# A change to a kernel

A Trainium2 kernel in Tile. Each change is traced through the code before it is run; then its result is given, and at the end why.

## The inputs

From the reference program:

~~~python
D_MODEL = 1024
BATCH = 1
SEQ = 1024
DEPTH = 1
DEC_BATCH = 8
DEC_SEQ = 4
PAST_LEN = 2048
PAGE_SIZE = 128
HEAD_DIM = 64
MIX_WIDTH = D_MODEL
ATT_WIDTH = MIX_WIDTH // 2
CONV_DIM = MIX_WIDTH - ATT_WIDTH
N_Q_HEADS = ATT_WIDTH // HEAD_DIM
N_KV_HEADS = 2
GQA_GROUP = N_Q_HEADS // N_KV_HEADS
CONV_GROUPS = CONV_DIM // HEAD_DIM
CONV_WIDTH = 3
WINDOW = 128
BLOCK = 128
N_BUCKETS = 32
MAX_DISTANCE = 128
D_FF = 2816
D_PLE = 256
RMS_EPS = 1e-6
IN_COLS = ATT_WIDTH + 2 * N_KV_HEADS * HEAD_DIM + 3 * CONV_DIM
NEG_INF = -1e30
kernel_name = "hybrid_swa_shortconv_macaron_decoder_step"
_drawn_inputs = setup_inputs
def setup_inputs(seed: int = 0) -> dict:
    key = jax.random.key(seed)
    ks = jax.random.split(key, 32)
    f32 = jnp.float32
    def nrm(k, shape, scale):
        return jax.random.normal(k, shape, f32) * scale
    def gain(k, shape):
        return 1.0 + 0.05 * jax.random.normal(k, shape, f32)
    win = min(WINDOW, PAST_LEN)
    D = D_MODEL
    return {
        "x_prompt": nrm(ks[0], (BATCH, SEQ, D), 1.0),
        "x_sample": nrm(ks[1], (DEC_BATCH, DEC_SEQ, D), 1.0),
        "p_prompt": nrm(ks[2], (DEPTH, BATCH, SEQ, D_PLE), 1.0),
        "p_sample": nrm(ks[3], (DEPTH, DEC_BATCH, DEC_SEQ, D_PLE), 1.0),
        "cache_k": nrm(ks[4], (DEPTH, DEC_BATCH, win, N_KV_HEADS, HEAD_DIM), 1.0),
        "cache_v": nrm(ks[5], (DEPTH, DEC_BATCH, win, N_KV_HEADS, HEAD_DIM), 1.0),
        "state_conv": nrm(ks[6], (DEPTH, DEC_BATCH, CONV_WIDTH - 1, CONV_DIM), 1.0),
        "rel_bias": nrm(ks[7], (N_BUCKETS, N_Q_HEADS), 0.5),
        "g_ffn1": gain(ks[8], (DEPTH, D)),
        "w1_gate": nrm(ks[9], (DEPTH, D, D_FF), D ** -0.5),
        "w1_up": nrm(ks[10], (DEPTH, D, D_FF), D ** -0.5),
        "w1_down": nrm(ks[11], (DEPTH, D_FF, D), D_FF ** -0.5),
        "g_mix": gain(ks[12], (DEPTH, D)),
        "w_in": nrm(ks[13], (DEPTH, D, IN_COLS), D ** -0.5),
        "q_norm": gain(ks[14], (DEPTH, HEAD_DIM)),
        "k_norm": gain(ks[15], (DEPTH, HEAD_DIM)),
        "sinks": nrm(ks[16], (DEPTH, N_Q_HEADS), 1.0),
        "w_conv": nrm(ks[17], (DEPTH, CONV_WIDTH, CONV_DIM), CONV_WIDTH ** -0.5),
        "w_out": nrm(ks[18], (DEPTH, MIX_WIDTH, D), MIX_WIDTH ** -0.5),
        "g_ffn2": gain(ks[19], (DEPTH, D)),
        "w2_gate": nrm(ks[20], (DEPTH, D, D_FF), D ** -0.5),
        "w2_up": nrm(ks[21], (DEPTH, D, D_FF), D ** -0.5),
        "w2_down": nrm(ks[22], (DEPTH, D_FF, D), D_FF ** -0.5),
        "g_ple": gain(ks[23], (DEPTH, D)),
        "w_ple_gate": nrm(ks[24], (DEPTH, D, D), D ** -0.5),
        "w_ple_proj": nrm(ks[25], (DEPTH, D_PLE, D), D_PLE ** -0.5),
    }
def setup_inputs(seed=0):
    import zlib
    import numpy as np
    out = dict(_drawn_inputs(seed))
    spreads = {}
    factors = {'q_norm': 8.0, 'sinks': 8.0, 'g_ffn2': 3.669, 'g_ple': 7.761}
    for name, (base, spread) in spreads.items():
        noise = np.random.default_rng([zlib.crc32(name.encode()), seed]).standard_normal(out[name].shape)
        drawn = base * np.exp(spread * noise) if base else spread * noise
        out[name] = __import__('jax').numpy.asarray(drawn.astype(out[name].dtype))
    for name, factor in factors.items():
        out[name] = (out[name] * factor).astype(out[name].dtype)
    return out
~~~

## The kernel

This version passes the check below. Parts that the changes do not touch are left out, as marked.

~~~python
from contextlib import ExitStack
import concourse.bass as bass
import concourse.tile as tile
from concourse import mybir
from concourse._compat import with_exitstack
F32 = mybir.dt.float32
F32R = mybir.dt.float32r
I32 = mybir.dt.int32
AF = mybir.ActivationFunctionType
ALU = mybir.AluOpType
AX = mybir.AxisListType
P = 128
D = 1024
KT = 8
SEQ = 1024
NS = 32
NT = 1056
NB = 8
FF = 22
EPS = 1e-6
NEG = -1e30
CS = [0, 384, 768]
CW = [384, 384, 288]
CT = [3, 3, 3]
# ... lines 25 to 31 stand in the diff
WC = 32
GQ, GK = 44, 45
SK, SKS = 46, 54
BD = 56
BO = 64
NVEC = 66
HALF = [slice(0, 64), slice(64, 128)]
ARENA = 49152
OPAT = [
    {1: 8448, 2: 10560, 3: 12672, 5: 14784, 6: 16896, 7: 19008, 4: 21120, 0: 35776},
    {1: 23232, 2: 25344, 3: 27456, 0: 29568, 4: 29568, 7: 35776},
]
# ... lines 44 to 57 stand in the diff
URAW = [42560, 43584]
URAW2 = [6144, 7168]
MIXAT = [0, 3072, 42560]
SLOT = [21504 + 1056 * i for i in range(9)] + [46720, 47776]
WOUT2 = [21504 + 2048 * i for i in range(4)]
@with_exitstack
def tile_decoder_layer(
    ctx, tc, xT, peT, vecs, ident_d, table, onehot, w1gu, w1d, win, wout, w2gu, w2d, wpp, wpg,
    kcT, vc, stT, yT, kwpT, vwp, cvp, kwsT, vws, cvs,
):
# ... lines 68 to 71 left out
    small = ctx.enter_context(tc.tile_pool(name="small", bufs=2))
    dram = ctx.enter_context(tc.tile_pool(name="dram", bufs=1, space=bass.MemoryType.DRAM))
# ... lines 74 to 77 left out
    def at(name, o, n, dt=F32, rows=P):
        assert o + n <= ARENA
        key = (name, o, n)
        if key not in placed:
            placed[key] = nc.alloc_sbuf_tensor_at(f"{name}_a{o}", [P, n], dt, offset=base + 4 * o).ap()
        return placed[key][:rows]
    xr = at("x", 0, KT * NT).rearrange("p (k t) -> p k t", k=KT)
    X = [xr[:, k] for k in range(KT)]
# ... lines 86 to 93 left out
    def psb(pool=None):
        return (pool or mm).tile([P, 512], F32, name="ps", tag="ps")
    now = [0]
# ... lines 97 to 106 left out
        while flag not in flags:
# ... lines 108 to 110 left out
    st = {"dma": 0, "split": 0, "done": 0, "end": 0}
# ... lines 112 to 120 left out
    def split_one():
        i = st["split"]
        pump_dma()
        raw = raws.pop(i)
        hi = at("whi", unit_at(i), 1024, F32R)
        lo = at("wlo", unit_at(i) + 1024, 1024, F32R)
        nc.scalar.copy(out=hi, in_=raw)
# ... lines 128 to 136 left out
        while i not in parts:
# ... lines 138 to 140 left out
    def wdone(i):
        assert i == st["done"], (i, st)
        parts.pop(i)
        st["done"] += 1
    def tick(split=True):
        now[0] += 1
        if split and can_split():
            split_one()
        while queue and min(queue)[0] <= now[0]:
            run_first()
    def drain():
        while queue:
            run_first()
    UNIT = {}
    def add_units(name, ap, n):
        UNIT[name] = len(units)
        for i in range(n):
            units.append(ap[i])
    add_units("win", win, 18)
    add_units("wout", wout, 8)
    add_units("wpg", wpg, 8)
# ... lines 162 to 168 stand in the diff
    ones = const.tile([P, 1], F32, name="ones")
    nc.vector.memset(ones, 1.0)
    nc.scalar.dma_start(out=vec, in_=vecs)
    nc.scalar.dma_start(out=ident, in_=ident_d)
    warm = wtile("warm", shape=[P, P])
    nc.vector.memset(warm, 0.0)
    wps = psb(sm)
    for _ in range(12):
        nc.tensor.matmul(wps[:, :P], lhsT=warm, rhs=warm, start=True, stop=True)
    xnh, xnl = [None] * 3, [None] * 3
    accs = [None] * 3
    rbs = {}
    def rsqrt_chain(*parts):
# ... lines 182 to 186 left out
        for _ in range(3):
# ... lines 188 to 194 left out
        rsqrt_chain((ms, y, small.tile([P, n], F32, name="nt", tag=f"nt{n}", bufs=1 if n > 6 else 2)))
    def tiles_of(c):
        return [(i, i * P, min(P, CW[c] - i * P)) for i in range(CT[c])]
    def cols(c):
# ... lines 199 to 205 stand in the diff
            sq = wtile("sq")
            nc.scalar.activation(out=sq[:, :W], in_=X[k][:, cols(c)], func=AF.Square)
            nc.gpsimd.tensor_tensor(out=accs[c], in0=accs[c], in1=sq[:, :W], op=ALU.add)
    def xn_tiles(c):
        W = CW[c]
# ... lines 211 to 217 stand in the diff
        nc.vector.scalar_tensor_tensor(out=xnl[c][k], in0=X[k][:, cols(c)], scalar=gc, in1=xnh[c][k].bitcast(F32), op0=ALU.mult, op1=ALU.subtract)
    def rb_of(name, s):
        if name not in rbs:
            rbs[name] = slot(s, [P, NT], F32, "rb")
        return rbs[name]
    def norm_r(c, name, s, d=2):
        W = CW[c]
        def stat():
            p2 = psb(sm)
            ms = small.tile([P, 3], F32, name="pms", tag="pms")
            r = small.tile([P, 3], F32, name="pr", tag="pr")
            nc.vector.memset(ms, 1.0)
            for i, o, n in tiles_of(c):
                nc.tensor.matmul(p2[:n, i:i + 1], lhsT=accs[c][:, o:o + n], rhs=ones, start=True, stop=True)
            nf = 3 if c < 2 else 2
            nc.vector.tensor_scalar(out=ms[:, :nf], in0=p2[:, :nf], scalar1=1.0 / D, scalar2=EPS, op0=ALU.mult, op1=ALU.add)
            if nf < 3:
                nc.vector.tensor_scalar(out=ms[:NS, 2:3], in0=p2[:NS, 2:3], scalar1=1.0 / D, scalar2=EPS, op0=ALU.mult, op1=ALU.add)
            small_chain(ms, r, 3)
            p3 = psb(sm)
            for i, o, n in tiles_of(c):
                nc.tensor.matmul(p3[:, o:o + n], lhsT=r[:n, i:i + 1].broadcast_to([n, P]), rhs=ident[:n, :n], start=True, stop=True)
            nc.scalar.copy(out=rb_of(name, s)[:, cols(c)], in_=p3[:, :W])
            flags.add((name, c))
        after(d, stat)
# ... lines 243 to 259 stand in the diff
    def split(hi, lo, src, neg=False):
        if neg:
            nc.scalar.activation(out=hi, in_=src, func=AF.Identity, scale=-1.0)
            nc.vector.scalar_tensor_tensor(out=lo, in0=src, scalar=-1.0, in1=hi.bitcast(F32), op0=ALU.mult, op1=ALU.subtract)
        else:
            nc.scalar.copy(out=hi, in_=src)
            nc.vector.tensor_tensor(out=lo, in0=src, in1=hi.bitcast(F32), op=ALU.subtract)
    wn_ = [0]
    def wload(gu, j):
        r = []
        for i in range(4):
            t = at("wr", WRAW + 512 * (wn_[0] % 6), 512)
            wn_[0] += 1
            nc.sync.dma_start(out=t, in_=gu[j, i])
            r.append(t)
        return r
    def whl(base):
        return at("wh", base, 512, F32R), at("wl", base + 512, 512, F32R)
    class Weights:
        def __init__(self, gu, j):
            r = wload(gu, j)
            s = [at("ws", WS + 512 * i, 512) for i in range(4)]
            add = nc.gpsimd.tensor_tensor
            add(out=s[0], in0=r[2], in1=r[3], op=ALU.add)
            add(out=s[1], in0=s[0], in1=r[0], op=ALU.add)
            add(out=s[2], in0=r[0], in1=r[2], op=ALU.add)
            add(out=s[3], in0=s[1], in1=r[1], op=ALU.add)
            self.of = {1: r[0], 2: r[1], 3: s[3], 4: r[3], 5: s[0], 6: s[1], 7: s[2]}
            self.w = {}
        def split(self, o):
            self.w[o] = whl(WAT[o])
            split(self.w[o][0], self.w[o][1], self.of[o])
        def __getitem__(self, o):
            return self.w[o]
    def lead_weights(gu, j):
        r = wload(gu, j)
        places = [WAT[6], WAT[7], WAT[3], WS] if j % 2 else [WAT[1], WAT[2], WAT[5], WAT[4]]
        w = []
        for i in range(4):
            w.append(whl(places[i]))
            nc.scalar.copy(out=w[i][0], in_=r[i])
            nc.vector.tensor_tensor(out=w[i][1], in0=r[i], in1=w[i][0].bitcast(F32), op=ALU.subtract)
# ... lines 302 to 309 stand in the diff
    def op_pair(c, o, part, kp):
        return op_t(c, o, part, kp).rearrange("p (k t) -> p k t", k=2)
    def op_k(c, o, part, k):
        return op_t(c, o, part, k // 2)[:, HH * (k % 2):HH * (k % 2 + 1)]
# ... lines 314 to 319 stand in the diff
                ks = slice(k * P, (k + 1) * P)
                last = k == 3
                bh, bl = op_k(self.ch, o, 0, k), op_k(self.ch, o, 1, k)
                nc.tensor.matmul(ps[:, :HH], lhsT=wh[:, ks], rhs=bh, start=(start and k == 0), stop=False, skip_group_check=True)
                nc.tensor.matmul(ps[:, :HH], lhsT=wl[:, ks], rhs=bh, start=False, stop=False, skip_group_check=True)
                nc.tensor.matmul(ps[:, :HH], lhsT=wh[:, ks], rhs=bl, start=False, stop=last, skip_group_check=True)
        def step(self, o):
            if o == 1:
                self.b = psb()
            elif o == 5:
                self.c = psb()
            elif o == 2:
                self.a = psb()
            ps = self.b if o in (1, 6, 7, 4) else self.c if o in (5, 3) else self.a
            self.product(o, ps, o in (1, 5, 2))
# ... lines 335 to 340 stand in the diff
                of.step(o)
    gn = [0]
    def g_tile():
# ... lines 344 to 359 stand in the diff
            nc.scalar.activation(out=th, in_=g, func=AF.Tanh, scale=0.5)
            nc.vector.scalar_tensor_tensor(out=g, in0=th, scalar=1.0, in1=g, op0=ALU.add, op1=ALU.mult)
        def out1(self):
            nc.scalar.copy(out=self.g[:, 0], in_=self.b[:, :HH])
        def out5(self):
            pass
        def out2(self):
            nc.vector.tensor_tensor(out=self.g[:, 0], in0=self.a[:, :HH], in1=self.g[:, 0], op=ALU.add)
            self.silu(0)
        def out6(self):
            nc.scalar.copy(out=self.g[:, 1], in_=self.b[:, :HH])
        def out7(self):
            self.u = wtile("u", shape=[P, HH])
            nc.vector.tensor_copy(out=self.u, in_=self.c[:, :HH])
            nc.vector.scalar_tensor_tensor(out=self.u, in0=self.b[:, :HH], scalar=-1.0, in1=self.u, op0=ALU.mult, op1=ALU.subtract)
        def out3(self):
            nc.vector.tensor_tensor(out=self.g[:, 1], in0=self.c[:, :HH], in1=self.g[:, 1], op=ALU.add)
            self.silu(1)
# ... lines 378 to 384 stand in the diff
            blocks = [(w[2 * row], (1, 0)[h]), (w[2 * row + 1], (2, 3)[h])]
            for bi, ((wh, wl), o) in enumerate(blocks):
                for k in range(4):
                    ks = slice(k * P, (k + 1) * P)
                    bh, bl = op_k(c, o, 0, k), op_k(c, o, 1, k)
                    first, last = bi == 0 and k == 0, bi == 1 and k == 3
                    nc.tensor.matmul(ps[:, :HH], lhsT=wh[:, ks], rhs=bh, start=first, stop=False)
                    nc.tensor.matmul(ps[:, :HH], lhsT=wl[:, ks], rhs=bh, start=False, stop=False)
                    nc.tensor.matmul(ps[:, :HH], lhsT=wh[:, ks], rhs=bl, start=False, stop=last)
            return ps
        for h in range(2):
            ps = halfmm(0, h)
            th = th_tile()
            nc.scalar.activation(out=th, in_=ps[:, :HH], func=AF.Tanh, scale=0.5)
            nc.vector.scalar_tensor_tensor(out=g[:, h], in0=th, scalar=1.0, in1=ps[:, :HH], op0=ALU.add, op1=ALU.mult)
            yield
        for h in range(2):
            ps = halfmm(1, h)
            nc.vector.tensor_tensor(out=g[:, h], in0=ps[:, :HH], in1=g[:, h], op=ALU.mult)
# ... lines 404 to 422 left out
    def n_stat(c):
# ... lines 424 to 428 left out
        rows = [(0, P), (P, P), (2 * P, HH - 2 * P)]
# ... lines 430 to 448 left out
    def split_op(c, o, kp, src, neg=False):
        split(op_pair(c, o, 0, kp), op_pair(c, o, 1, kp), src, neg)
    def n_y(c, kp, g, j):
# ... lines 452 to 456 left out
        for h in range(2):
            split_op(c, ((1, 0), (2, 3))[j][h], kp, block(c, 2 * kp + 4 * j, h))
    tmp3 = lambda name: wtile(name, shape=[P, 2, HH])
    def n_t5(c, kp):
        t = tmp3("nt1")
        nc.gpsimd.tensor_tensor(out=t, in0=block(c, 2 * kp, 0), in1=block(c, 2 * kp, 1), op=ALU.subtract)
        split_op(c, 5, kp, t)
    tcell = {}
    def n_t7(c, kp):
        t = tcell[c, kp] = tmp3("nt3")
        nc.gpsimd.tensor_tensor(out=t, in0=block(c, 2 * kp, 1), in1=block(c, 2 * kp + 4, 1), op=ALU.subtract)
        split_op(c, 7, kp, t, True)
    def n_t6(c, kp):
        t = tmp3("nt2")
        nc.gpsimd.tensor_tensor(out=t, in0=tcell[c, kp], in1=block(c, 2 * kp, 0), op=ALU.subtract)
        split_op(c, 6, kp, t)
        tcell[c, kp] = t
    def n_t4(c, kp):
        t = tmp3("nt4")
        nc.gpsimd.tensor_tensor(out=t, in0=tcell[c, kp], in1=block(c, 2 * kp + 4, 0), op=ALU.add)
# ... lines 477 to 483 stand in the diff
            for _ in lead_group(lead[j], j, c, g_tile()):
                for _ in range(per):
                    if bg:
                        bg.pop(0)()
                now[0] += 1
        n1 = len(bg)
        lead[1] = lead_weights(gu, 1)
        run(0, 0, -(-n1 // 8))
        run(1, 0, -(-n1 // 8))
        while bg:
            bg.pop(0)()
        for kp in range(2):
            for f in (n_t5, n_t7, n_t6, n_t4):
                bg.append(lambda f=f, kp=kp: f(0, kp))
        for kp in range(2):
            bg.append(lambda kp=kp: n_t5(1, kp))
        run(0, 1)
        lead[2] = lead_weights(gu, 2)
        run(1, 1)
        run(2, 0)
        while bg:
            bg.pop(0)()
        run(2, 1)
        w = Weights(gu, LEAD)
        for o in OPS:
            w.split(o)
        for kp in range(2):
            for f in (n_t7, n_t6, n_t4):
                f(1, kp)
        prev = None
# ... lines 514 to 616 stand in the diff
    def bias_table():
        tb = const.tile([33, 8], F32, name="tb")
        oh = wtile("oh", shape=[33, TBL])
        nc.gpsimd.dma_start(out=tb, in_=table)
        nc.gpsimd.dma_start(out=oh, in_=onehot)
        ps = psb(sm)
        nc.tensor.matmul(ps[:8, :TBL], lhsT=tb, rhs=oh, start=True, stop=True)
        t = wtile("tbv", shape=[8, TBL])
        nc.vector.tensor_copy(out=t, in_=ps[:8, :TBL])
        nc.gpsimd.dma_start(out=tb_d, in_=t)
        flat = tb_d.rearrange("h m -> (h m)")
        nc.gpsimd.dma_start(out=rep_d, in_=flat.unsqueeze(0).broadcast_to([P, PITCH]))
    pv = peT.rearrange("p (k t) -> p k t", k=2)
    PL = 14784
    praw = [at("praw", PL + 1056 * k, 1056) for k in range(2)]
    ph = [at("peh", PL + 2112 + 1056 * k, 1056, F32R) for k in range(2)]
    pl = [at("pel", PL + 4224 + 1056 * k, 1056, F32R) for k in range(2)]
    qraw = [at("wppr", PL + 6336 + 1024 * k, 1024) for k in range(2)]
    qh = [at("wpph", PL + 8384 + 1024 * k, 1024, F32R) for k in range(2)]
    ql = [at("wppl", PL + 10432 + 1024 * k, 1024, F32R) for k in range(2)]
# ... lines 637 to 673 left out
    steps0 = chunk0_steps(G1)
    for k in range(KT):
        n_square(0, k)
    steps0.pop(0)()
# ... lines 678 to 680 left out
    while steps0:
        steps0.pop(0)()
    lw1 = lead_weights(w1gu, 0)
    for k in range(KT):
        nc.sync.dma_start(out=chunk(k, 1), in_=xin[:, k, HC:NT])
# ... lines 686 to 688 left out
    for m in range(4, 8):
        for c in range(2):
            pe_group(m, c)
    for k in range(KT):
# ... lines 693 to 720 stand in the diff
    ks = [slot(0, [P, 1056], F32R, "ks0"), slot(10, [P, 1056], F32R, "ks1")]
    kend = at("kend", 31520, 160)
    vtm = slot(1, [P, 8, P], F32, "vtm")
    vsm = at("vsm", 44864, P, rows=NS)
# ... lines 725 to 727 left out
    misc = at("misc", 31008, 512)
# ... lines 729 to 731 left out
    sst = at("sst", 14592, 64).rearrange("p (i b s) -> p i b s", i=4, b=8)
    rep_f = rep_d.rearrange("q m -> (q m)")
    rows = rep_f[127:127 + 127 * (PITCH - 1)].rearrange("(q r) -> q r", r=PITCH - 1)
    lastrow = rep_f[127 + 127 * (PITCH - 1):]
    for h in range(8):
        o = h * TBL
        nc.gpsimd.dma_start(out=bias[h // 4][:127, h % 4], in_=rows[:, o:o + 256])
# ... lines 739 to 751 left out
        W = CW[c]
        kg = wtile("kg")
        sq = wtile("ksq")
        nc.vector.tensor_tensor(out=kg[:, :W], in0=ps[:, :W], in1=rbc("nm", c), op=ALU.mult)
# ... lines 756 to 787 left out
        W = CW[c]
        vT = wtile("vT")
        nc.vector.tensor_tensor(out=vT[:, :W], in0=ps[:, :W], in1=rbc("nm", c), op=ALU.mult)
# ... lines 791 to 807 left out
        W = CW[c]
        sq = wtile("qsq")
        z = wtile("qz")
        nc.vector.tensor_tensor(out=z[:, :W], in0=ps[:, :W], in1=rbc("nm", c), op=ALU.mult)
# ... lines 812 to 841 left out
    def block_tasks(b):
        c, qo = b // 3, (b % 3) * P
        k0 = (b - 1) * P if b else 0
        kw = 256 if b else P
        bo_ = 256 - kw
        S, PT, cell = [None, None], [None, None], {}
        def split():
            qh = slot(8, [P, 4, 2, P], F32R, "qh")
            ql = at("ql", 31008, 512, F32R).rearrange("p (i q) -> p i q", i=4)
            cell["q"] = qh, ql
            for kv in range(2):
                own, other = HALF[kv], HALF[1 - kv]
                q = mix[c][own, :, qo:qo + P][:, 0:4]
                nc.scalar.copy(out=qh[own, :, kv], in_=q)
                nc.scalar.copy(out=qh[other, :, kv], in_=q)
                nc.vector.tensor_tensor(out=ql[own], in0=q, in1=qh[own, :, kv].bitcast(F32), op=ALU.subtract)
# ... lines 858 to 878 left out
        def softmax(kv):
# ... lines 880 to 885 left out
            nm = small.tile([P, 4], F32, name="nm", tag="nm")
# ... lines 887 to 913 left out
    def sample_tasks():
        S, PT = [None, None], [None, None]
        def scores(kv):
# ... lines 917 to 931 left out
            nm = small.tile([P, 1], F32, name="snm", tag="snm")
# ... lines 933 to 970 left out
        for d, fn in lst:
            after(t0 + d, fn)
    for c in range(3):
        ps = proj(U0, c)
# ... lines 975 to 978 left out
        ps = proj(U0 + 1, c)
# ... lines 980 to 997 left out
        for d, fn in lst:
# ... lines 999 to 1002 left out
    def half():
# ... lines 1004 to 1006 left out
    def proj2(u, c):
        wh, wl = wget(u)
        ps = psb()
        W = CW[c]
        for k in range(KT):
            ks = slice(k * P, (k + 1) * P)
# ... lines 1013 to 1019 left out
        W = CW[c]
# ... lines 1021 to 1092 left out
        ps = proj(UO + m, c)
# ... lines 1094 to 1098 left out
    steps0 = chunk0_steps(G2)
    lw2 = None
    order = [(m, c) for m0 in (0, 4) for c in (0, 1) for m in range(m0, m0 + 4)] + [(m, 2) for m in range(KT)]
    for m, c in order:
        if (m, c) == (0, 1):
            while st["split"] < 26:
                split_one()
            load_xm(range(5, KT))
# ... lines 1107 to 1109 left out
        tick()
        if c == 1:
            n_square(0, m)
            nc.sync.dma_start(out=xs_d[:, m, 0:HC], in_=X[m][:, 0:HC])
        if c == 2:
            n_square(1, m)
            nc.sync.dma_start(out=xs_d[:, m, HC:NT], in_=X[m][:, HC:NT])
            if steps0:
                steps0.pop(0)()
# ... lines 1119 to 1141 stand in the diff
    def ple_proj(m):
        pproj[m] = at("pp", SLOT[m % 6], NT)
        nc.sync.dma_start(out=pproj[m], in_=pp_d[:, m])
    def ple_gate(m, c):
        pgate[m, c] = proj(UG + m, c)
        tick()
    def ple(m, c):
        W = CW[c]
        psg = pgate.pop((m, c))
        th = wtile("pth")
        nc.vector.tensor_tensor(out=th[:, :W], in0=psg[:, :W], in1=rbc("np", c), op=ALU.mult)
        nc.scalar.activation(out=th[:, :W], in_=th[:, :W], func=AF.Tanh, scale=0.5)
        t = wtile("pt")
        nc.vector.scalar_tensor_tensor(out=t[:, :W], in0=th[:, :W], scalar=1.0, in1=pproj[m][:, cols(c)], op0=ALU.add, op1=ALU.mult)
        x = X[m][:, cols(c)]
        nc.vector.scalar_tensor_tensor(out=x, in0=t[:, :W], scalar=0.5, in1=x, op0=ALU.mult, op1=ALU.add)
        nc.sync.dma_start(out=yT[:, m * NT + CS[c]:m * NT + CS[c] + W], in_=x)
# ... lines 1159 to 1190 left out
def kernel(**inputs):
# ... lines 1192 to 1199 left out
    arrays["xT"] = xt.reshape(P, KT * NT)
    pall = np.concatenate([a["p_prompt"].reshape(SEQ, 256), a["p_sample"].reshape(NS, 256)])
    arrays["peT"] = pall.T.reshape(2, P, SEQ + NS).transpose(1, 0, 2).reshape(P, 2 * (SEQ + NS))
    vec = np.zeros((P, NVEC), f)
    for o, n in ((G1, "g_ffn1"), (GM, "g_mix"), (G2, "g_ffn2"), (GP, "g_ple")):
        vec[:, o:o + 8] = a[n][0].reshape(8, P).T
    vec[:, WC:WC + 12] = a["w_conv"][0].reshape(3, 4, P).transpose(2, 1, 0).reshape(P, 12)
    vec[:, GQ] = np.tile(a["q_norm"][0], 2)
    vec[:, GK] = np.tile(a["k_norm"][0], 2)
    vec[:, SK:SK + 8] = a["sinks"][0][None]
    vec[:, SKS:SKS + 2] = np.repeat(a["sinks"][0].reshape(2, 4).T, NS, axis=0)
    row = np.arange(P)
    vec[:, BD:BD + 8] = np.where((row[:, None] // 4) % 8 == np.arange(8)[None], 0.0, NEG)
    vec[:, BO:BO + 2] = row[:, None] // 64 == np.arange(2)[None]
    arrays["vecs"] = vec
    arrays["ident"] = np.eye(P, dtype=f)
    arrays["table"] = np.concatenate([a["rel_bias"], np.full((1, 8), NEG, f)])
    arrays["onehot"] = _onehot()
    def ffn_in(g, u):
# ... lines 1219 to 1225 stand in the diff
    heads = [np.concatenate([w[:, i * 64:(i + 1) * 64], w[:, (i + 4) * 64:(i + 5) * 64]], axis=1) for i in range(4)]
    order = [w[:, 512:640], w[:, 640:768], *heads]
    for i in range(4):
        order += [w[:, o + i * P:o + (i + 1) * P] for o in (1280, 1792, 768)]
    arrays["win"] = _cols(np.concatenate(order, axis=1))
    w = a["w_out"][0]
    rows = [w[h * 64:(h + 1) * 64] for i in range(4) for h in (i, i + 4)] + [w[512:]]
    arrays["wout"] = _cols(np.concatenate(rows))
    arrays["w2gu"] = ffn_in("w2_gate", "w2_up")
    arrays["w2d"] = ffn_out("w2_down")
    arrays["wpp"] = a["w_ple_proj"][0].reshape(2, P, D)
    arrays["wpg"] = _cols(a["w_ple_gate"][0])
    arrays["kcT"] = a["cache_k"][0].reshape(NB, P, P).transpose(2, 0, 1).reshape(P, NB * P)
    arrays["vc"] = a["cache_v"][0].reshape(NB, P, P).transpose(1, 0, 2).reshape(P, NB * P)
    arrays["stT"] = a["state_conv"][0].reshape(NB, 2, 4, P).transpose(3, 2, 0, 1).reshape(P, 64)
    arrays = {f"in_{k}_dram": np.ascontiguousarray(v) for k, v in arrays.items()}
    nc = _bacc.Bacc("TRN2", target_bir_lowering=False, num_devices=1)
    args = [nc.dram_tensor(n, v.shape, F32, kind="ExternalInput").ap() for n, v in arrays.items()]
    outs = [(P, KT * (SEQ + NS)), (P, P), (P, P), (P, 4, 2), (P, NB, P), (NB, P, P), (P, 4, 16)]
    args += [nc.dram_tensor(f"out_{i}_dram", s, F32, kind="ExternalOutput").ap() for i, s in enumerate(outs)]
# ... lines 1246 to 1260 left out
~~~

## The check

Each version is built for the chip and then run in the instruction-level simulator with its race detector on. The run must end, and the outputs must be finite and agree with the reference within bounds. A version can fail by a data race, a semaphore race, a deadlock, NaN or inf, wrong values, a read of memory that it has not written, or a refusal by the build. The simulator fills memory that was never written with NaN and refuses most reads of bytes that still belong to an earlier tile. Tile gives a tile its slot at its first write; tiles of one tag take their slots in the order in which the code first writes them, while other ready work may be reordered; a deadlock over slots is found when the kernel is built. The race detector takes semaphore waits and drains, with what follows from them, as order. Queue order serves between TensorE's matmuls and transposes, except in the row-tile case below; on another engine it does not order a compute instruction's write after an earlier compute instruction's read, whatever the distance. It also counts as data races, when nothing orders them, two engines on one PSUM bank and 32-partition quadrant, reads included; two matmuls from different row tiles of one tiling mode into one bank and quadrant; and two Pool instructions in which different Q7 cores both read or both write the same 16 partitions, the cores being counted from each operand's start partition. A wait on an engine's compute instruction covers its earlier compute instructions. Most reads of SBUF or PSUM bytes last written under another tensor's name are refused, padding included.

## Change 1, to the kernel above

~~~diff
--- before.py
+++ after.py
@@ -25,7 +25,6 @@
 HC = 528
 HH = 264
 LEAD = 3
-HT = 11
 TBL = 383
 PITCH = 8 * TBL
 G1, GM, G2, GP = 0, 8, 16, 24
@@ -44,14 +43,29 @@
 WAT = {5: 31680, 4: 32704, 6: 33728, 7: 34752, 1: 37888, 2: 38912, 3: 39936}
 WS = 40960
 WRAW = 43008
-GAT, NG = 46080, 3
-THAT = 47664
-HAT = [8448, 16896, 25344]
-DWAT = [40960, 31680]
-STAGE = [35904 + 384 * i for i in range(13)] + [45184 + 384 * i for i in range(9)]
+GAT, NG = 46080, 5
+THAT = 48720
+PAIRS = 11
+UNITS = (1, 2, 3, 5, 6, 7, 4)
+PAIRAT = [
+    {1: 8448, 5: 9504, 2: 10560, 6: 11616, 3: 12672, 4: 13728, 7: 14784},
+    {1: 15840, 5: 16896, 7: 17952, 2: 19008, 6: 20064, 3: 21120, 4: 22176},
+    {1: 23232, 5: 24288, 2: 25344, 6: 26400, 7: 27456, 3: 28512, 4: 29568},
+    {1: 30624, 5: 35776, 7: 36832, 2: 44800, 6: 45856, 3: 46912, 4: 47968},
+]
+DWAT = {5: 31680, 4: 32704, 6: 33728, 7: 34752, 1: 37888, 2: 38656, 3: 39424}
+DWS = 40960
+DRAW = 42496
+FRAG = [1056 * k + 528 for k in (0, 4, 1, 5, 2, 6, 3)]
+FRAG10 = [44800, 35776, 36304, 36832, 37360, 30624, 31152]
+FLUSH = [
+    (0, 0, 1), (1, 0, 2), (2, 0, 3), (3, 0, 3), (0, 1, 4), (1, 2, 5), (2, 3, 6), (3, 3, 6), (0, 4, 7),
+    (1, 5, 8), (2, 6, 9), (3, 6, 9), (0, 7, 10), (1, 8, 11), (2, 9, 11), (3, 9, 11), (0, 10, 11),
+]
+KORD = (1, 5, 2, 6, 3, 7, 0, 4)
 XNAT = [
-    [35904 + 768 * k for k in range(6)] + [45184, 45952],
     [8448 + 768 * k for k in range(8)],
+    [38976, 35904, 45184, 37440, 39744, 36672, 45952, 38208],
     [16896 + 576 * k for k in range(8)],
 ]
 UAT = [40512, 14848, 31680, 33728]
@@ -162,7 +176,8 @@
     xin = xT.rearrange("p (k t) -> p k t", k=KT)
     xs_d = dram.tile([P, KT, NT], F32, name="xs_d")
     xm_d = dram.tile([P, KT, NT], F32, name="xm_d")
-    hd = dram.tile([FF, P, NT], F32, name="hd")
+    hd = dram.tile([4, P, NT], F32, name="hd")
+    hop = dram.tile([PAIRS, 7, P, NT], F32, name="hop")
     pp_d = dram.tile([P, KT, NT], F32, name="pp_d")
     vec = const.tile([P, NVEC], F32, name="vec")
     ident = const.tile([P, P], F32, name="ident")
@@ -199,7 +214,7 @@
         return slice(CS[c], CS[c] + CW[c])
     def square(c, k):
         W = CW[c]
-        if k == 0:
+        if k == KORD[0]:
             accs[c] = at("acc", SLOT[10] + CS[c], W)
             nc.scalar.activation(out=accs[c], in_=X[k][:, cols(c)], func=AF.Square)
         else:
@@ -211,7 +226,7 @@
         xnh[c] = [at("xnh", o, W, F32R) for o in XNAT[c]]
         xnl[c] = [at("xnl", o + W, W, F32R) for o in XNAT[c]]
     def prep(c, k, g):
-        if k == 0:
+        if k == KORD[0]:
             xn_tiles(c)
         gc = vec[:, g + k:g + k + 1]
         nc.scalar.activation(out=xnh[c][k], in_=X[k][:, cols(c)], func=AF.Identity, scale=gc)
@@ -243,17 +258,17 @@
     def rbc(name, c):
         need((name, c))
         return rbs[name][:, CS[c]:CS[c] + CW[c]]
-    def mm_group(ps, W, pairs, before=None):
+    def mm_group(ps, W, pairs):
         n = len(pairs)
         for k, (wh, wl, xh, xl) in enumerate(pairs):
             nc.tensor.matmul(ps[:, :W], lhsT=wh, rhs=xh, start=(k == 0), stop=False)
             nc.tensor.matmul(ps[:, :W], lhsT=wl, rhs=xh, start=False, stop=False)
             nc.tensor.matmul(ps[:, :W], lhsT=wh, rhs=xl, start=False, stop=(k == n - 1))
-    def proj(u, c, mid=None):
+    def proj(u, c):
         wh, wl = wget(u)
         ps = psb()
         W = CW[c]
-        pairs = [(wh[:, k * P:(k + 1) * P], wl[:, k * P:(k + 1) * P], xnh[c][k], xnl[c][k]) for k in range(KT)]
+        pairs = [(wh[:, k * P:(k + 1) * P], wl[:, k * P:(k + 1) * P], xnh[c][k], xnl[c][k]) for k in KORD]
         mm_group(ps, W, pairs)
         return ps
     OPS = (1, 5, 2, 6, 7, 3, 4)
@@ -302,8 +317,8 @@
         return w
     def op_at(c, o):
         if c == 1 and o in (5, 6):
-            k0 = 4 * (o - 5)
-            return [[(k0 + 2 * part + kp) * NT for kp in range(2)] for part in range(2)]
+            k0 = 2 * (o - 5)
+            return [[(k0 + part + 4 * kp) * NT for kp in range(2)] for part in range(2)]
         return [[OPAT[c][o] + 1056 * part + 528 * kp for kp in range(2)] for part in range(2)]
     def op_t(c, o, part, kp):
         return at(f"b{'hl'[part]}{o}_{c}", op_at(c, o)[part][kp], 2 * HH, F32R)
@@ -314,6 +329,7 @@
     class Quad:
         def __init__(self, w, c):
             self.w, self.ch, self.follow = w, c, None
+            self.then = {}
         def product(self, o, ps, start):
             wh, wl = self.w[o]
             for k in range(4):
@@ -335,6 +351,12 @@
             getattr(self, f"out{o}")()
             if self.follow:
                 self.follow.split(o)
+            for fn in self.then.get(o, ()):
+                fn()
+            for _ in range(2):
+                if hops:
+                    hops.pop(0)()
+    hops = []
     def segment(q, p):
         for o, of in ((1, q), (5, q), (7, p), (2, q), (6, q), (3, p), (4, p)):
             if of:
@@ -344,16 +366,60 @@
         t = at("g", GAT + 528 * (gn[0] % NG), 528).rearrange("p (i t) -> p i t", i=2)
         gn[0] += 1
         return t
-    tn = [0]
     def th_tile():
-        t = at("th", THAT + HH * (tn[0] % 2), HH)
-        tn[0] += 1
+        t = at("th", THAT, HH)
         return t
+    def hop_frag(frags, i, o, n, name):
+        return at(name, frags[i] + o, n, F32R)
+    def hop_steps(pr, c, src, frags):
+        cell = {}
+        sub, add = ALU.subtract, ALU.add
+        pool = nc.gpsimd.tensor_tensor
+        def t1():
+            e, o = cell["s"] = src()
+            cell["a"], cell["b"] = tmp3("hta"), tmp3("htb")
+            pool(out=cell["a"][:, 0], in0=e[:, 0], in1=e[:, 1], op=sub)
+            pool(out=cell["b"][:, 0], in0=e[:, 1], in1=o[:, 1], op=sub)
+        def t2():
+            e, o = cell["s"]
+            pool(out=cell["a"][:, 1], in0=cell["b"][:, 0], in1=e[:, 0], op=sub)
+            pool(out=cell["b"][:, 1], in0=cell["a"][:, 1], in1=o[:, 0], op=add)
+        e0 = [hop_frag(frags, 0, HH * part, HH, "sge") for part in range(2)]
+        two = [[hop_frag(frags, 1 + 2 * i + part, 0, HC, "sg") for part in range(2)] for i in range(3)]
+        v2 = lambda t: t.rearrange("p (i t) -> p i t", i=2)
+        def dst(u, n, part):
+            o = part * HC + c * HH
+            return hop[pr, u:u + n, :, o:o + HH].rearrange("u p t -> p u t")
+        def store(i):
+            for part in range(2):
+                nc.sync.dma_start(out=dst(1 + 2 * i, 2, part), in_=v2(two[i][part]).bitcast(F32))
+        def store_e():
+            for part in range(2):
+                nc.sync.dma_start(out=hop[pr, 0, :, part * HC + c * HH:part * HC + (c + 1) * HH], in_=e0[part].bitcast(F32))
+        return [
+            t1, t2,
+            lambda: split(e0[0], e0[1], cell["s"][0][:, 0]),
+            lambda: split(v2(two[0][0]), v2(two[0][1]), cell["s"][1]),
+            store_e,
+            lambda: split(v2(two[1][0]), v2(two[1][1]), cell["a"]),
+            lambda: store(0),
+            lambda: split(v2(two[2][0]), v2(two[2][1]), cell["b"], True),
+            lambda: store(1),
+            lambda: store(2),
+        ]
+    gs = {}
+    def from_ring(pr, c):
+        return lambda: (gs.pop((2 * pr, c)), gs.pop((2 * pr + 1, c)))
+    def from_hd(pr, c):
+        t = [tmp3("hd0"), tmp3("hd1")]
+        for i in range(2):
+            nc.sync.dma_start(out=t[i].rearrange("p i t -> p (i t)"), in_=hd[2 * pr + i, :, c * HC:(c + 1) * HC])
+        return lambda: t
     class GateUp(Quad):
         def __init__(self, w, j, c):
             super().__init__(w, c)
             self.j = j
-            self.g = g_tile()
+            self.g = gs[j, c] = g_tile()
         def silu(self, i):
             th = th_tile()
             g = self.g[:, i]
@@ -378,7 +444,8 @@
             nc.gpsimd.tensor_tensor(out=self.g[:, 1], in0=self.g[:, 1], in1=self.u, op=ALU.mult)
         def out4(self):
             nc.vector.scalar_tensor_tensor(out=self.g[:, 0], in0=self.b[:, :HH], scalar=-1.0, in1=self.g[:, 0], op0=ALU.mult, op1=ALU.mult)
-            nc.sync.dma_start(out=hd[self.j, :, self.ch * HC:(self.ch + 1) * HC], in_=self.g.rearrange("p i t -> p (i t)"))
+            if self.j < 4:
+                nc.sync.dma_start(out=hd[self.j, :, self.ch * HC:(self.ch + 1) * HC], in_=self.g.rearrange("p i t -> p (i t)"))
     def lead_group(w, j, c, g):
         def halfmm(row, h):
             ps = psb()
@@ -477,7 +544,7 @@
         split_op(c, 4, kp, t, True)
     def chunk0_steps(g):
         return [lambda: n_stat(0)] + [lambda kp=kp, j=j: n_y(0, kp, g, j) for j in range(2) for kp in range(2)]
-    def gate_up(gu, g, lw, steps, before_end):
+    def gate_up(gu, g, lw, steps, down):
         lead = {0: lw}
         bg = list(steps)
         def run(j, c, per=1):
@@ -514,103 +581,134 @@
         for j in range(LEAD, FF):
             for c in range(2):
                 q = GateUp(w, j, c)
-                if c and j + 1 < FF:
-                    q.follow = w = Weights(gu, j + 1)
+                if c:
+                    q.follow = w = Weights(gu, j + 1) if j + 1 < FF else down.weights(0)
+                assert not hops
+                if j >= 6 and j % 2 == 0:
+                    hops.extend(hop_steps(j // 2 - 1, c, from_ring(j // 2 - 1, c), FRAG))
+                elif j in (5, 7):
+                    hops.extend(hop_steps((j - 5) // 2, c, from_hd((j - 5) // 2, c), FRAG))
+                if j == FF - 1:
+                    down.first(q)
                 segment(q, prev)
                 prev = q
-                before_end(j, c)
-        segment(None, prev)
-    def h_hi(c, q):
-        return at("hh", HAT[c] + 2 * q * CW[c], CW[c], F32R)
-    def h_lo(c, q):
-        return at("hl", HAT[c] + (2 * q + 1) * CW[c], CW[c], F32R)
-    def h_raw(c, q):
-        return at("hr", HAT[c] + (2 * q + 1) * CW[c], CW[c])
-    def h_load(q, c, t):
-        nc.sync.dma_start(out=t, in_=hd[q, :, CS[c]:CS[c] + CW[c]])
-    def h_split(c, q, t):
-        hi, lo = h_hi(c, q), h_lo(c, q)
-        nc.scalar.copy(out=hi, in_=t)
-        nc.vector.tensor_tensor(out=lo, in0=t, in1=hi.bitcast(F32), op=ALU.subtract)
-    class DownProj:
+                if j == 8 and c == 1 and gu is w1gu:
+                    bias_table()
+        return prev
+    dn_ = [0]
+    class DownWeights(Weights):
+        def __init__(self, dn, row, p0, p1):
+            n = self.n = (p1 - p0) * P
+            r = []
+            for i in range(4):
+                t = at("dr", DRAW + 384 * (dn_[0] % 6), 384)[:, :n]
+                dn_[0] += 1
+                nc.sync.dma_start(out=t, in_=dn[row, i, :, p0 * P:p1 * P])
+                r.append(t)
+            s = [at("dws", DWS + 384 * i, 384)[:, :n] for i in range(4)]
+            add = nc.gpsimd.tensor_tensor
+            add(out=s[0], in0=r[2], in1=r[3], op=ALU.add)
+            add(out=s[1], in0=s[0], in1=r[0], op=ALU.add)
+            add(out=s[2], in0=r[0], in1=r[2], op=ALU.add)
+            add(out=s[3], in0=s[1], in1=r[1], op=ALU.add)
+            self.of = {1: r[0], 2: r[1], 3: s[3], 4: r[3], 5: s[0], 6: s[1], 7: s[2]}
+            self.w = {}
+        def split(self, o):
+            b = DWAT[o]
+            self.w[o] = at("vh", b, 384, F32R)[:, :self.n], at("vl", b + 384, 384, F32R)[:, :self.n]
+            split(self.w[o][0], self.w[o][1], self.of[o])
+    def unit(pr, o, dt=F32R):
+        return at("pair" if dt == F32R else "pair_in", PAIRAT[pr % 4][o], NT, dt)
+    class DownQuad(Quad):
+        def __init__(self, w, c, flush, done):
+            super().__init__(w, c)
+            self.row, self.p0, self.p1 = flush
+            self.done = done
+        def product(self, o, ps, start):
+            wh, wl = self.w[o]
+            n = self.p1 - self.p0
+            for i in range(n):
+                ks = slice(i * P, (i + 1) * P)
+                u = unit(self.p0 + i, o)
+                bh, bl = (u[:, part * HC + self.ch * HH:part * HC + (self.ch + 1) * HH] for part in range(2))
+                nc.tensor.matmul(ps[:, :HH], lhsT=wh[:, ks], rhs=bh, start=(start and i == 0), stop=False, skip_group_check=True)
+                nc.tensor.matmul(ps[:, :HH], lhsT=wl[:, ks], rhs=bh, start=False, stop=False, skip_group_check=True)
+                nc.tensor.matmul(ps[:, :HH], lhsT=wh[:, ks], rhs=bl, start=False, stop=(i == n - 1), skip_group_check=True)
+        def put(self, ps, up, h):
+            o = self.ch * HC + h * HH
+            x = X[self.row + 4 * up][:, o:o + HH]
+            nc.vector.scalar_tensor_tensor(out=x, in0=ps[:, :HH], scalar=(0.25, -0.25)[up], in1=x, op0=ALU.mult, op1=ALU.add)
+        def out1(self):
+            self.put(self.b, 0, 0)
+        def out5(self):
+            pass
+        def out2(self):
+            self.put(self.a, 0, 0)
+        def out6(self):
+            self.put(self.b, 0, 1)
+        def out7(self):
+            self.put(self.b, 1, 1)
+            self.put(self.c, 1, 1)
+        def out3(self):
+            self.put(self.c, 0, 1)
+        def out4(self):
+            self.put(self.b, 1, 0)
+            now[0] += 1
+            if self.done:
+                self.done()
+    class Down:
         def __init__(self, dn, src, hook):
             self.dn, self.src, self.hook = dn, src, hook
-            self.w = {}
-            self.pre = {}
-        def wload(self, i):
-            half, m = divmod(i, KT)
-            o = DWAT[i % 2]
-            hi, lo = at("dwh", o, HT * P, F32R), at("dwl", o + HT * P, HT * P, F32R)
-            raw = at("dwr", o + 2 * HT * P, HT * P)
-            nc.sync.dma_start(out=raw, in_=self.dn[half, m])
-            nc.scalar.copy(out=hi, in_=raw)
-            nc.vector.tensor_tensor(out=lo, in0=raw, in1=hi.bitcast(F32), op=ALU.subtract)
-            self.w[i] = (hi, lo)
-        def early(self, j, c):
-            if j == FF - 3 and c == 1:
-                for q in range(10):
-                    o = q * NT + HC if q < 8 else THAT + 2 * HH + 384 * (q - 8)
-                    self.pre[q] = at("hr", o, CW[0])
-                    h_load(q, 0, self.pre[q])
-            if j == FF - 1 and c == 0:
-                self.wload(0)
-            if j == FF - 1 and c == 1:
-                for q in range(10):
-                    h_split(0, q, self.pre[q])
-                h_load(10, 0, h_raw(0, 10))
-                h_split(0, 10, h_raw(0, 10))
-        def inplace(self, c):
-            for q in range(HT):
-                t = h_raw(c, q)
-                h_load(q, c, t)
-                h_split(c, q, t)
-        def load_x(self, m):
-            nc.sync.dma_start(out=X[m], in_=self.src[:, m])
-        def stage(self, c):
-            self.pre = {}
-            for q in range(HT):
-                t = at("hr", STAGE[q + (HT if c == 1 else 0)], CW[0])[:, :CW[c]]
-                h_load(HT + q, c, t)
-                self.pre[c, q] = t
-        def staged(self, c):
-            for q in range(HT):
-                h_split(c, q, self.pre[c, q])
-        def group(self, i, c):
-            wh, wl = self.w[i]
-            m = i % KT
-            ps = psb()
-            W = CW[c]
-            pairs = [(wh[:, q * P:(q + 1) * P], wl[:, q * P:(q + 1) * P], h_hi(c, q), h_lo(c, q)) for q in range(HT)]
-            mm_group(ps, W, pairs)
-            x = X[m][:, cols(c)]
-            nc.vector.scalar_tensor_tensor(out=x, in0=ps[:, :W], scalar=0.25, in1=x, op0=ALU.mult, op1=ALU.add)
-            tick()
-        def run(self):
-            self.inplace(1)
-            self.load_x(0)
-            self.load_x(1)
-            self.wload(1)
-            self.inplace(2)
-            for m in range(2, KT):
-                self.load_x(m)
-            pre = {}
-            for i in range(2 * KT):
-                for c in range(3):
-                    self.group(i, c)
-                    if i == KT - 1:
-                        self.pre = pre[c]
-                        self.staged(c)
-                        if c == 0:
-                            self.stage(2)
-                            pre[2] = self.pre
-                    if i >= KT:
-                        self.hook(i - KT, c)
-                if i + 2 < 2 * KT:
-                    self.wload(i + 2)
-                if i == 2:
-                    for c in (0, 1):
-                        self.stage(c)
-                        pre[c] = self.pre
+        def weights(self, i):
+            return DownWeights(self.dn, *FLUSH[i])
+        def load(self, pr, *ops):
+            for o in ops:
+                nc.sync.dma_start(out=unit(pr, o, F32), in_=hop[pr, UNITS.index(o)])
+        def load_x(self, *rows):
+            for m in rows:
+                nc.sync.dma_start(out=X[m], in_=self.src[:, m])
+        def first(self, q):
+            ld = self.load
+            if q.ch == 0:
+                q.then = {
+                    1: [lambda: ld(0, 1, 5)], 5: [lambda: ld(0, 7), lambda: ld(1, 1)], 2: [lambda: ld(0, 2, 6)],
+                    6: [lambda: ld(1, 5, 7)], 7: [lambda: ld(1, 2, 6)], 3: [lambda: ld(0, 3, 4)], 4: [lambda: ld(1, 3, 4)],
+                }
+            else:
+                q.then = {
+                    5: [lambda: self.load_x(0, 4)], 3: [lambda: self.load_x(1, 5), lambda: ld(2, 1, 5, 2, 6)],
+                    4: [lambda: ld(2, 7, 3, 4), lambda: self.load_x(2, 6, 3, 7)],
+                }
+        def run(self, prev):
+            w = prev.follow
+            last_use = {}
+            for i, (row, p0, p1) in enumerate(FLUSH):
+                for pr in range(p0, p1):
+                    last_use[pr] = i
+            last_row = {f[0]: i for i, f in enumerate(FLUSH)}
+            for i, f in enumerate(FLUSH):
+                nxt = None
+                for c in range(2):
+                    if c == 0 and i + 1 < len(FLUSH):
+                        nxt = self.weights(i + 1)
+                    done = (lambda r=f[0], c=c: self.hook(r, c)) if last_row[f[0]] == i else None
+                    q = DownQuad(w, c, f, done)
+                    if c:
+                        q.follow = nxt
+                        for pr in range(f[1], f[2]):
+                            if last_use[pr] == i and pr + 4 < PAIRS:
+                                for o in UNITS:
+                                    q.then.setdefault(o, []).append(lambda pr=pr, o=o: self.load(pr + 4, o))
+                    if i in (1, 2) and c == 0:
+                        hops.extend(hop_steps(10, i - 1, from_ring(10, i - 1), FRAG10))
+                    segment(q, prev)
+                    prev = q
+                    if i == 2 and c:
+                        while hops:
+                            hops.pop(0)()
+                        self.load(3, 1, 5, 7, 2, 6, 3, 4)
+                w = nxt
+            segment(None, prev)
     tb_d = dram.tile([8, TBL], F32, name="tb_d")
     rep_d = dram.tile([P, PITCH], F32, name="rep_d")
     bs_d = dram.tile([P, 2, 132], F32, name="bs_d")
@@ -693,28 +791,33 @@
         n_square(1, k)
     def chunk1_steps(g):
         return [lambda: n_stat(1)] + [lambda kp=kp, j=j: n_y(1, kp, g, j) for j in range(2) for kp in range(2)]
-    def mid_hook(m, c):
-        square(c, m)
-        if c == 0:
-            prep(0, m, GM)
-        if c == 2:
-            nc.sync.dma_start(out=xm_d[:, m], in_=X[m])
-        if m == 6 and c == 2:
-            st["end"] = 2
-        if m == KT - 1:
-            norm_r(c, "nm", 9, 4 if c < 2 else 2)
-            if c:
-                prep(c, m, GM)
-            if c < 2:
-                for k in range(KT - 1):
-                    prep(c + 1, k, GM)
-    dp = DownProj(w1d, xin, mid_hook)
-    def at_end(j, c):
-        if j == 8 and c == 1:
-            bias_table()
-        dp.early(j, c)
-    gate_up(w1gu, G1, lw1, chunk1_steps(G1), at_end)
-    dp.run()
+    def norm_hook(g, name, end, xm):
+        def hook(r, ch):
+            rows = (r, r + 4)
+            for m in rows:
+                for c in ((0,), (1, 2))[ch]:
+                    square(c, m)
+                if ch == 0:
+                    prep(0, m, g)
+                else:
+                    if xm:
+                        nc.sync.dma_start(out=xm_d[:, m], in_=X[m])
+                    if r in (1, 2):
+                        prep(1, m, g)
+            if r == 3 and ch == 1:
+                st["end"] = end
+            if r == 0:
+                if ch == 0:
+                    norm_r(0, name, 9, 1)
+                else:
+                    for c in (1, 2):
+                        norm_r(c, name, 9, c + 1)
+                        for k in KORD:
+                            if c == 2 or k % 4 in (0, 3):
+                                prep(c, k, g)
+        return hook
+    dp = Down(w1d, xin, norm_hook(GM, "nm", 2, True))
+    dp.run(gate_up(w1gu, G1, lw1, chunk1_steps(G1), dp))
     st["end"] = 26
     mix = [at("mix", MIXAT[c], KT * CW[c]).rearrange("p (k w) -> p k w", k=KT) for c in range(3)]
     U0 = UNIT["win"]
@@ -1119,23 +1222,9 @@
             if m == 4:
                 lw2 = lead_weights(w2gu, 0)
     drain()
-    def ple_hook(m, c):
-        square(c, m)
-        if c == 0:
-            prep(0, m, GP)
-        if m == 6 and c == 2:
-            st["end"] = 28
-        if m == KT - 1:
-            norm_r(c, "np", 9, 4 if c < 2 else 2)
-            if c:
-                prep(c, m, GP)
-            if c < 2:
-                for k in range(KT - 1):
-                    prep(c + 1, k, GP)
     rbs.clear()
-    dp = DownProj(w2d, xs_d, ple_hook)
-    gate_up(w2gu, G2, lw2, chunk1_steps(G2), dp.early)
-    dp.run()
+    dp = Down(w2d, xs_d, norm_hook(GP, "np", 28, False))
+    dp.run(gate_up(w2gu, G2, lw2, chunk1_steps(G2), dp))
     st["end"] = 34
     UG = UNIT["wpg"]
     pgate, pproj = {}, {}
@@ -1219,7 +1308,8 @@
         both = np.stack([_cols(a[g][0]), _cols(a[u][0])], axis=1)
         return both.reshape(FF, 2, P, 2, 512).transpose(0, 1, 3, 2, 4).reshape(FF, 4, P, 512)
     def ffn_out(d):
-        return a[d][0].reshape(2, HT, P, KT, P).transpose(0, 3, 2, 1, 4).reshape(2, KT, P, HT * P)
+        t = a[d][0].reshape(PAIRS, 2, P, 2, 4, P)
+        return t.transpose(4, 3, 1, 2, 0, 5).reshape(4, 4, P, PAIRS * P)
     arrays["w1gu"] = ffn_in("w1_gate", "w1_up")
     arrays["w1d"] = ffn_out("w1_down")
     w = a["w_in"][0]
~~~

### Trace

1. The hunks, in order.
 - Constants: `NG` goes from 3 to 5 and `THAT` to 48720. `PAIRAT`, `DWAT`, `DWS`, `DRAW`, `FRAG`, `FRAG10`, `FLUSH`, `KORD` and a new `XNAT` arrive; `HAT` and `STAGE` go.
 - DRAM: `hd` shrinks to 4 rows, and `hop` [11, 7, P, 1056] is added.
 - `square`/`prep`: the first trip is keyed on `KORD[0]` = 1 instead of 0.
 - `proj` sums in `KORD` order; `mm_group` loses an unused argument.
 - `op_at`: chunk 1's operands 5 and 6 move to other x rows.
 - `Quad.step` gains `then` and pops two `hops` per step.
 - `hop_steps` forms seven operands per pair in fragments and stores them in `hop`.
 - `GateUp` keeps g in `gs`; `out4` stores `hd` only for j < 4.
 - `gate_up` takes `down` and returns the last quad.
 - `DownWeights`, `unit`, `DownQuad` and `Down` replace `DownProj`.
 - `norm_hook` replaces both hooks; `ffn_out` is laid out anew.

2. Space, in fp32 words of `ARENA = 49152`.
 - g ring: 46080 + 5·528 = 48720, which is `THAT`; one th tile ends at 48984.
 - `DWS` + 4·384 = 42496 = `DRAW`; `DRAW` + 6·384 = 44800, where pair 3's unit 2 starts.
 - Pair 3's unit 4 ends at 47968 + 1056 = 49024.
 - `DWAT[3]` ends at 39424 + 768 = 40192; `DWAT[7]` ends at 35520, below pair 3's unit 5 at 35776.
 The assert in `at` holds everywhere, with 128 words (512 bytes) spare at the tightest place.

3. Do the fragments hit live operands? `FRAG` takes words 528 to 1055 of x rows 0, 4, 1, 5, 2, 6, 3. Chunk 1's operand 5 now has k0 = 0, so rows 0, 4, 1, 5 from word 0, each 528 words; operand 6 has k0 = 2, so rows 2, 6, 3, 7. The halves are disjoint. The raw chunk-1 columns in the upper halves are last used by `n_t7, n_t6, n_t4` at c = 1, written before the j loop. The first hop is at j = 5. No conflict.

4. Does `hops` empty in time for `assert not hops`? `hop_steps` returns 10 entries. A segment runs 7 steps and pops up to 14. At j = 5, 6, 7, 8 and so on each extension is consumed within its own segment. At j = 21 nothing is added. Pair 10 is added in flushes 1 and 2 at c = 0 and drained by the following segments and the explicit loop.

5. Does the g ring live long enough? Pair 2 is tiles 4 and 5, both chunks, consumed at j = 6. Tiles (4,0), (4,1), (5,0), (5,1) and the new (6,0) make exactly five. At (6,1) the ring returns to (4,0)'s place. The pair 2, c = 0 sources are read during segment (6,0), whose pops finish by its fifth step, before (6,1)'s `out1` writes. The same pattern holds for later pairs.

6. Early pair loads in `first`. With c = 0, after step 1, `ld(0, 1, 5)` covers 8448 to 10559, exactly chunk 0's operand 1. After step 5, 14784 to 16895 is operand 5's. After steps 2, 6 and 7 the covered ranges are 10560, 16896 and 19008, each 2112 words, matching operands 2, 6 and 7. Steps 3 and 4 match 12672 and 21120. With c = 1, rows 0 and 4 are reloaded after operand 5, and pair 2 falls on 23232 to 30623 after operands 1, 2, 3 and 4 are spent. Placement is sound.

7. Who writes the pair bytes, and under which name? `unit` reads:
 `return at("pair" if dt == F32R else "pair_in", PAIRAT[pr % 4][o], NT, dt)`
 and `at` keys on `(name, o, n)` and allocates `f"{name}_a{o}"`. So unit (0, 1) is two tensors on the same words 8448 to 9503: `pair_a8448` in F32R and `pair_in_a8448` in F32.

8. The write is `nc.sync.dma_start(out=unit(pr, o, F32), in_=hop[pr, UNITS.index(o)])`, so the last writer of those bytes is `pair_in_a8448`. The read is in `DownQuad.product`: `u = unit(self.p0 + i, o)`, default F32R, so the matmuls' `rhs` is `pair_a8448`. Is there any write under `pair`? `unit` has two callers, `load` with F32 and `product` with the default; the name "pair" occurs nowhere else in the printed code. No copy or split passes between the two names.

9. Could the alias be avoided by the lookup? No: `placed` would return one tensor only for an identical name, and the names differ. The reason for the alias is visible: the Trainium skill says a float32r destination makes a DMA a cast, which only the GpSimd queue may do, so the sync queue needs an F32 destination. That explains the type and does not give the bytes to `pair`. The fragments take the other route, writing under "sg" and reading `.bitcast(F32)` of that same tensor, and the removed code wrote and read "hr" under one name.

10. When is it met? `FLUSH[0]` is (0, 0, 1): product of operand 1, i = 0, pair 0, chunk 0, in the first `segment(q, prev)` of `run`. Its first matmul reads `pair_a8448` columns 0 to 263, last written by the DMA into `pair_in_a8448` (earlier by operand tensors). The check refuses most reads of bytes last written under another tensor's name. Nothing in the schedule can change that; both orders of the DMA leave a foreign owner.

11. Remaining places, briefly. Weights: `split` writes "vh"/"vl" at fixed 384 and slices to n, read under the same names. Layout: a row block has p0..p1 pairs with 128 columns each, and `transpose(4, 3, 1, 2, 0, 5)` gives [row, (output half, tile parity), partition, pair·128], which fits `dn[row, i, :, p0 * P:p1 * P]`. `put` reads one PSUM operand and one SBUF operand, which is legal on VectorE. In `out7` the b bank holds products 1, 6, 7 and c holds 5, both complete. `KORD` starts at row 1, and `norm_hook` visits rows 1, 2, 3, 0 by `FLUSH`'s last uses 14, 15, 16... in fact row 0 ends at index 16, row 1 at 13, row 2 at 14, row 3 at 15, so row 1 is first and `accs` is created before its sums.

12. Weighing: space, ring life, hop draining and early loads close. The pair units do not: they are filled only as `pair_in` and read only as `pair`. The build is likely to succeed, since the addresses are in range and the types are legal. The forecast is a refusal in simulation at the first down-projection matmul, on every schedule. The remaining doubt is whether the ownership rule treats fixed-address aliases so strictly.

Verdict before the run: it reads memory that it has not written, or goes out of bounds (chance of passing: 17 in 100).

### Result

The version read memory that it had not written, or went out of bounds.

~~~text
RuntimeError: Attempt to read data for sbuf tensor pair_a8448_6163 (id: 291) accessed memory that's potentially conflicting with
  - pair_in_a8448_5898 (line 96, id: 257)
~~~

## Trying a fix

Steps 7 to 10 found it: pair_a8448_6163 is the `product` operand, pair_in_a8448_5898 the `load` destination, both at word 8448. With no copy or split between them, one tensor must own both accesses. Two later slips are mended too: `dws` refilled before its last splits, and `prep(0, 5)` over pair 8's unit 3.

~~~diff
--- before.py
+++ after.py
@@ -65,5 +65,5 @@
 KORD = (1, 5, 2, 6, 3, 7, 0, 4)
 XNAT = [
-    [8448 + 768 * k for k in range(8)],
+    [8448 + 768 * k for k in (0, 1, 2, 3, 5, 4, 6, 7)],
     [38976, 35904, 45184, 37440, 39744, 36672, 45952, 38208],
     [16896 + 576 * k for k in range(8)],
@@ -618,6 +618,6 @@
             self.w[o] = at("vh", b, 384, F32R)[:, :self.n], at("vl", b + 384, 384, F32R)[:, :self.n]
             split(self.w[o][0], self.w[o][1], self.of[o])
-    def unit(pr, o, dt=F32R):
-        return at("pair" if dt == F32R else "pair_in", PAIRAT[pr % 4][o], NT, dt)
+    def unit(pr, o):
+        return at("pair", PAIRAT[pr % 4][o], NT, F32R)
     class DownQuad(Quad):
         def __init__(self, w, c, flush, done):
@@ -664,5 +664,5 @@
         def load(self, pr, *ops):
             for o in ops:
-                nc.sync.dma_start(out=unit(pr, o, F32), in_=hop[pr, UNITS.index(o)])
+                nc.sync.dma_start(out=unit(pr, o).bitcast(F32), in_=hop[pr, UNITS.index(o)])
         def load_x(self, *rows):
             for m in rows:
@@ -690,5 +690,5 @@
                 nxt = None
                 for c in range(2):
-                    if c == 0 and i + 1 < len(FLUSH):
+                    if c and i + 1 < len(FLUSH):
                         nxt = self.weights(i + 1)
                     done = (lambda r=f[0], c=c: self.hook(r, c)) if last_row[f[0]] == i else None
~~~

The F32 view leaves the DMA uncast and the bytes under `pair`. Building `nxt` at c = 1 follows the pending splits 7 and 3, which read `s[2]` and `s[3]`. Row 5's tiles move to 11520 to 12287, clear of unit 3 at 12672, which chunk 1 of flush 13 still reads after the chunk-0 hook. No space is added. The main risks are a build refusal of float32r operands filled by an F32 DMA, and left-out lines; passing is likelier than not. Chance of passing: 66 in 100.

The patched version passed the check.

The run confirms one `pair` tensor with an F32 view: writer and reader are now one tensor, a cure, and the feared build refusal did not come. The moved `nxt` and the reordered tiles passed with it, so neither is proven by itself. The patched version was not run on a chip.

## Why change 1 failed

The rule that decides the case comes from the stated check: most reads of bytes last written under another tensor's name are refused. Before the change, `h_load` and `h_split` used one tensor named "hr".

A chip would read the right bits through this alias if the order held: both names have one address, and the bits were formed as F32R by `split`. That needs Tile to order each DMA before the matmuls that read its bytes, and each refill after those matmuls, across the two names, which is not settled here. With one tensor, writer and reader no longer depend on that.

The trace in hindsight. Steps 7 to 10 decided it and hold. The run settles step 12's doubt whether fixed-address aliases count. Step 8's search for other writers of "pair" covers printed lines only, and step 3 rests on the left-out `block`. Step 11 checked the names of the down weights and not the life of their sums. Step 2 did not set the new `XNAT` places against the pair units, so step 12 is too wide where it says that space closes.

The trace missed two hazards, which the message does not report; the patch mends both, though no run showed either.

In the failing version `run` calls `self.weights(i + 1)` at c = 0, which overwrites the four sums at `DWS`. At that point `prev.follow` still has to split units 7 and 3 of flush i from `s[2]` and `s[3]`, so those units would hold sums of the next flush's weights. The patched version makes the call one segment later, after those splits.

In flush 13, `(1, 8, 11)`, the c = 0 quad's `done` calls `prep(0, 5, g)`. Its low part covered words 12672 to 13055, inside pair 8's unit 3 (12672 to 13727). The c = 1 quad reads that unit's columns 264 to 527, from word 12936, one segment later. The patched version puts row 5's tiles at 11520 to 12287, inside units 2 and 6, which the c = 1 quad has already used, and row 4's at 12288 to 13055, written only in a later hook.

To carry over. When a change lets tensors of different names share bytes at fixed addresses, check that each read uses the name its bytes were last written under, and that the DMA queue may write the dtype it is given. A view of one tensor in another dtype keeps the name.
